# A change to a kernel

A Trainium2 kernel in Tile. Each change is traced through the code before it is run; then its result is given, and at the end why.

## The inputs

From the reference program:

~~~python
D_MODEL = 1024
BATCH = 1
SEQ = 256
DEPTH = 2
GRID_W = 64
CTX_LEN = 256
HEAD_DIM = 64
A_HEADS = 4
A_KV_HEADS = 2
A_BLOCK = 128
A_WINDOW = 128
ROPE_BASE = 10000.0
SSD_HEADS = 8
SSD_HEAD_DIM = 64
SSD_INNER = SSD_HEADS * SSD_HEAD_DIM
SSD_GROUPS = 2
SSD_STATE = 64
SSD_CONV = 5
SSD_CHUNK = 128
SSD_CONV_DIM = SSD_INNER + 2 * SSD_GROUPS * SSD_STATE
NA_HEADS = 4
NA_WIN_ROWS = 8
NA_WIN_COLS = 16
A_WIDTH = A_HEADS * HEAD_DIM
NA_WIDTH = NA_HEADS * HEAD_DIM
D_MIX = A_WIDTH + SSD_INNER + NA_WIDTH
A_IN = (A_HEADS + 2 * A_KV_HEADS) * HEAD_DIM
SSD_IN = SSD_INNER + SSD_CONV_DIM + 2 * SSD_HEADS
NA_IN = 3 * NA_WIDTH
N_IN = A_IN + SSD_IN + NA_IN
MOE_GROUPS = 4
MOE_EXPERTS = 8
MOE_TOPK = 2
D_EXPERT = 256
N_MOD = 6
RMS_EPS = 1e-6
NEG_INF = -1e30
kernel_name = 'hybrid_parallel_heads_diffusion_trunk'
F32 = jnp.float32
~~~

The reference program's inputs, by name, type and shape:

~~~text
x: float32 [1, 256, 1024]
c: float32 [1, 1024]
ctx: float32 [1, 256, 1024]
c_ctx: float32 [1024]
w_mod: float32 [2, 1024, 6144]
b_mod: float32 [2, 6144]
g_mix: float32 [2, 1024]
w_in: float32 [2, 1024, 2576]
attn_sink: float32 [2, 4]
ssd_conv_w: float32 [2, 5, 768]
ssd_conv_b: float32 [2, 768]
ssd_dt_bias: float32 [2, 2, 8]
ssd_a_log: float32 [2, 2, 8]
ssd_d: float32 [2, 8]
ssd_norm_g: float32 [2, 512]
na_rpb: float32 [2, 4, 15, 31]
w_out: float32 [2, 1024, 1024]
g_ffn: float32 [2, 1024]
w_router_group: float32 [2, 1024, 4]
b_router_group: float32 [2, 4]
w_router_expert: float32 [2, 1024, 32]
b_router_expert: float32 [2, 32]
w_exp_gate: float32 [2, 4, 8, 1024, 256]
w_exp_up: float32 [2, 4, 8, 1024, 256]
w_exp_down: float32 [2, 4, 8, 256, 1024]
g_final: float32 [1024]
~~~

## The kernel

This version passes the check below. Parts that the changes do not touch are left out, as marked.

~~~python
from contextlib import ExitStack
import concourse.bass as bass
import concourse.tile as tile
from concourse import mybir
from concourse._compat import with_exitstack
F32 = mybir.dt.float32
FR = mybir.dt.float32r
BF = mybir.dt.bfloat16
I32 = mybir.dt.int32
AF = mybir.ActivationFunctionType
ALU = mybir.AluOpType
AX = mybir.AxisListType
PSUM = bass.MemoryType.PSUM
DRAM = bass.MemoryType.DRAM
P = 128
D = 1024
KD = 8
EPS = 1e-6
BIGIDX = float(1 << 20)
SLOTS = 64
NEXP = 32
def _columns(*widths):
    out, n = {}, 0
    for name, w in widths:
        out[name] = (n, w)
        n += w
    return out, n
_CCOLS, NCC = _columns(("ident", 128), ("iota", 128), ("iota16", 16), ("w4", 4), ("w8", 8), ("hlc", 12))
_MCOLS, NMC = _columns(("triLE", 128), ("triGE", 128), ("sf", 128), ("sb", 128), ("ones", 128), ("cos", 256),
                       ("sin", 256))
@with_exitstack
def backbone(ctx: ExitStack, tc, I, out, dbg=None):
    nc = tc.nc
    V, S, G, T = nc.vector, nc.scalar, nc.gpsimd, nc.tensor
    def dump(name, ap):
        if dbg is not None and name in dbg:
            nc.scalar.dma_start(dbg[name], ap)
    per = ctx.enter_context(tc.tile_pool(name="per", bufs=1))
    ring = ctx.enter_context(tc.tile_pool(name="ring", bufs=1))
    o1 = ctx.enter_context(tc.tile_pool(name="o1", bufs=1))
    psum = ctx.enter_context(tc.tile_pool(name="psum", bufs=1, space=PSUM))
    dram = ctx.enter_context(tc.tile_pool(name="dram", bufs=1, space=DRAM))
    BANKS = {"mm": 2, "sp": 2, "tp": 1, "ys": 1, "sd": 1, "mod": 1}
    def ps(tag, shape=(P, 512)):
        return psum.tile(list(shape), F32, tag=tag, name=tag, bufs=BANKS[tag])
    NRING = 3
    NRING2 = (11, 12)
    def unit(src):
        n = src.shape[-1]
        t = ring.tile([P, 2048], F32, tag="w", name="w", bufs=NRING)
        nc.sync.dma_start(t[:, :n], src)
        return t
    def bcast_row(tile_, src, eng=nc.scalar):
        eng.dma_start(tile_, bass.AP(tensor=src.tensor, offset=src.offset, ap=[[0, P]] + list(src.ap)[-1:]))
    X = per.tile([P, 4, D], F32, name="X")
    cst = per.tile([P, NCC], F32, name="cst")
    onesb = per.tile([P, P], BF, name="onesb")
    sbb = per.tile([P, P], BF, name="sbb")
    gmx = per.tile([P, 2, 2, KD], F32, name="gmx")
    ssx = per.tile([P, 4, 2], F32, name="ssx")
    nhalf = per.tile([P, 4], F32, name="nhalf")
    V.memset(nhalf, -0.5)
    V.memset(onesb, 1.0)
    def C(name):
        o, n = _CCOLS[name]
        return cst[:, o:o + n]
    ident = C("ident")
    modrow = dram.tile([2, 2, 4, D], F32, name="modrow")
    h2d = dram.tile([512, D], F32, name="h2d")
    MD = {}
    def mod_setup(pool):
        cc = pool.tile([P, KD, 32], F32, name="cc")
        bm = pool.tile([24, 512], F32, name="bm")
        cin = pool.tile([P, 3, KD, 2], F32, name="cin")
# ... lines 75 to 79 left out
        nc.scalar.dma_start(gmx, I["gmix"])
        V.memset(cc, 0.0)
        V.tensor_scalar_mul(cin[:, 1], cin[:, 0], 0.5)
        S.activation(cin[:, 2], cin[:, 1], AF.Tanh)
        V.scalar_tensor_tensor(cc[:, :, 0:2], cin[:, 2], 1.0, cin[:, 1], op0=ALU.add, op1=ALU.mult)
        MD.update(cc=cc, bm=bm, pool=pool)
    mcols = {}
    def mod_gen(l, q, load):
        p = ps("mod")
        for k in range(KD):
            for h in range(2):
                w = load(I["wmod"][l, q, k, h], k % 2)
                for g in range(4):
                    T.matmul(p[32 * g:32 * g + 32, h * 256:(h + 1) * 256], MD["cc"][:, k, :], w[:, g * 256:(g + 1) * 256],
                             start=(k == 0 and h == 0), stop=False)
                if (k, h) != (KD - 1, 1):
                    yield
        for g in range(4):
            r = l * 12 + q * 4 + g
            T.matmul(p[32 * g:32 * g + 32, :], ident[0:24, r:r + 1].to_broadcast([24, 32]), MD["bm"],
                     start=False, stop=True)
        msb = MD["pool"].tile([P, 512], F32, tag="msb", name="msb", bufs=1)
        V.tensor_copy(msb, p)
        mc = per.tile([P, 2, KD, 2], F32, name=f"mc{l}{q}")
        p = ps("mod", (P, 4, 4, 32))
        for c in range(4):
            T.transpose(p[:, c].rearrange("p g r -> p (g r)"), msb[:, c * P:(c + 1) * P], ident)
        for g in range(4):
            V.tensor_copy(mc[:, g // 2, (g % 2) * 4:(g % 2) * 4 + 4, :], p[:, :, g, 0:2])
        if q != 1:
            ac = per.tile([P, KD, 2], F32, name=f"ac{l}{q}")
            V.scalar_tensor_tensor(ac, mc[:, 1 if q == 0 else 0], 1.0,
                                   gmx[:, q // 2, l, :, None].to_broadcast([P, KD, 2]), op0=ALU.add, op1=ALU.mult)
            mcols[l, q // 2, "a"] = ac
        if q != 2:
            mcols[l, q, "b"] = mc[:, q]
        if q > 0:
            for g in range(4):
                dst = modrow[l, :, 2 * q + g // 2 - 2, (g % 2) * 512:(g % 2) * 512 + 512]
                nc.scalar.dma_start(dst, msb[32 * g:32 * g + 2])
        yield
    def chain(*gens):
        for g in gens:
            yield from g
    def row(l, j, m, tile_):
        bcast_row(tile_, modrow[l, j, m - 2], nc.sync)
    def rstd_of(pool, ss, n, cnt):
        ms = pool.tile([P, cnt], F32, tag="ms", name="ms")
        rs = pool.tile([P, cnt], F32, tag="rs", name="rs")
        V.tensor_scalar(ms, ss, 1.0 / n, EPS, op0=ALU.mult, op1=ALU.add)
        G.tensor_tensor(rs, ms, nhalf[:, 0:cnt], op=ALU.pow)
        return rs
    ncopy = [0]
    def pcopy(dst, src):
        ncopy[0] += 1
        if ncopy[0] % 2:
            S.copy(dst, src)
        else:
            V.tensor_copy(dst, src)
    def squares(t, hv):
        S.activation(ps("sp"), X[:, t, hv * 512:(hv + 1) * 512], AF.Square, accum_out=ssx[:, t, hv:hv + 1])
    def wunit(l, u):
        if (l, u) in pre:
            return pre.pop((l, u))
        return unit(I["win"][l, u])
    pre = {}
    def mixers(l, mods, first_mods):
        need_ctx = l == 0
        NTK = 512
        nq = NTK if need_ctx else 256
        with ExitStack() as es:
            big = es.enter_context(tc.tile_pool(name=f"abig{l}", bufs=1))
            tp = es.enter_context(tc.tile_pool(name=f"atmp{l}", bufs=1))
            sm = es.enter_context(tc.tile_pool(name=f"asm{l}", bufs=6))
            if l == 0:
                mod_setup(tp)
            cstm = big.tile([P, NMC], F32, name="cstm")
            identb = big.tile([P, P], BF, name="identb")
            mb = big.tile([P, 2, P], BF, name="mb")
# ... lines 159 to 161 left out
            def M_(name):
                o, n = _MCOLS[name]
                return cstm[:, o:o + n]
# ... lines 165 to 167 left out
            def s2(shape, name):
                return tp.tile([P] + shape, F32, tag="s2", name=name, bufs=6)
            def t4(shape, name):
                return tp.tile([P] + shape, F32, tag="t4", name=name, bufs=4)
            def t2(shape, name):
                return tp.tile([P] + shape, F32, tag="t2", name=name, bufs=5)
            xh = big.tile([P, KD, NTK], FR, name="xh")
            xl = big.tile([P, KD, NTK], FR, name="xl")
            late = l == 0
            def modulate(ks, s, x_, eng=V):
                seg = slice(s * 256, (s + 1) * 256)
                V.tensor_copy(xh[:, ks, seg], x_)
                eng.tensor_tensor(xl[:, ks, seg], x_, xh[:, ks, seg].bitcast(F32), op=ALU.subtract)
            def normalised(ts, xn):
                s1 = sm.tile([P, 4], F32, tag="ss", name="s1")
                n = len(ts)
                V.tensor_tensor(s1[:, 0:n], ssx[:, ts[0]:ts[0] + n, 0], ssx[:, ts[0]:ts[0] + n, 1], op=ALU.add)
                rs = rstd_of(sm, s1[:, 0:n], D, n)
                for i, t in enumerate(ts):
                    if n == 4 and t == 2:
                        S.activation(xn[i], X[:, t, :], AF.Copy, scale=rs[:, i:i + 1])
                    else:
                        V.tensor_scalar_mul(xn[i], X[:, t, :], rs[:, i:i + 1])
            def transposed(k2, s, xn):
                p = ps(("sp", ("ys", "sd")[s])[k2 % 2], (P, 2, 256))
                for kk in range(2):
                    for i in range(2):
                        k = k2 * 2 + kk
                        T.transpose(p[:, kk, i * P:(i + 1) * P], xn[i][:, k * P:(k + 1) * P], ident)
                return p
            def split(w, n, eng=V):
                wh = tp.tile([P, 1024], FR, tag="wh", name="wh", bufs=2)[:, :n]
                wl = tp.tile([P, 1024], FR, tag="wl", name="wl", bufs=2)[:, :n]
                S.copy(wh, w)
                eng.tensor_tensor(wl, w, wh.bitcast(F32), op=ALU.subtract)
                return wh, wl
            class Tiles:
                def __init__(self, order):
                    self.order, self.w, self.ahead = list(order), {}, None
                    self.fetch()
                def fetch(self):
                    if not self.order:
                        self.ahead = None
                        return
                    u, ti = self.order.pop(0)
                    if u not in self.w:
                        self.w = {u: wunit(l, u)}
                    self.ahead = split(self.w[u][:, ti * 1024:(ti + 1) * 1024], 1024,
                                       G if l == 1 and (u, ti) == (0, 0) else V)
                def next(self):
                    wh, wl = (a.rearrange("p (k m) -> p k m", k=KD) for a in self.ahead)
                    self.fetch()
                    p = ps("mm")
                    for k in range(KD):
                        T.matmul(p, wh[:, k], xh[:, k], start=(k == 0), stop=False)
                        T.matmul(p, wh[:, k], xl[:, k], start=False, stop=False)
                        T.matmul(p, wl[:, k], xh[:, k], start=False, stop=(k == KD - 1))
                    return p
            def first_tiles():
                return Tiles((u, i) for u in range(3) for i in range(2))
            if late:
                xf = o1.tile([P, KD, NTK], F32, tag="oT", name="xf")
# ... lines 230 to 239 left out
                for k in range(KD):
                    for s in range(2):
                        seg = slice(s * 256, (s + 1) * 256)
                        if s:
                            S.activation(xf[:, k, seg], xf[:, k, seg], AF.Identity, bias=bc[:, k, s:s + 1],
                                         scale=ac[:, k, s:s + 1])
                        else:
                            V.tensor_scalar(xf[:, k, seg], xf[:, k, seg], ac[:, k, s:s + 1], bc[:, k, s:s + 1],
                                            op0=ALU.mult, op1=ALU.add)
                        modulate(slice(k, k + 1), s, xf[:, k:k + 1, seg])
                tl = first_tiles()
            else:
                tl = first_tiles()
                xn = o1.tile([P, 4, D], F32, tag="oT", name="xn")
                normalised(range(4), [xn[:, t] for t in range(4)])
                ac, bc = mcols[l, 0, "a"], mcols[l, 0, "b"]
                for k2 in range(4):
                    for s in range(2):
                        p = transposed(k2, s, [xn[:, 2 * s], xn[:, 2 * s + 1]])
                        x_ = s2([2, 256], "xf")
                        for kk in range(2):
                            k = 2 * k2 + kk
                            if s and kk:
                                V.tensor_scalar(x_[:, kk], p[:, kk], ac[:, k, s:s + 1], bc[:, k, s:s + 1],
                                                op0=ALU.mult, op1=ALU.add)
                            else:
                                S.activation(x_[:, kk], p[:, kk], AF.Identity, bias=bc[:, k, s:s + 1],
                                             scale=ac[:, k, s:s + 1])
                        modulate(slice(2 * k2, 2 * k2 + 2), s, x_, V if s else G)
            cw = big.tile([P, 6, 5], F32, name="cw")
            cb = big.tile([P, 6], F32, name="cb")
            dcol = big.tile([P, 4], F32, name="dcol")
            gcol = big.tile([P, 4], F32, name="gcol")
            dtb = big.tile([P, 16], F32, name="dtb")
            alg = big.tile([P, 16], F32, name="alg")
            snk = big.tile([P, 4], F32, name="snk")
# ... lines 276 to 286 left out
            def wN(ws, n, outs):
                def part(i):
                    w = ws[i // 2][:, (i % 2) * 2 * n:(i % 2 + 1) * 2 * n]
                    return [a.rearrange("p (k m) -> p k m", k=2) for a in split(w, 2 * n)]
                ahead = part(0)
                for i in range(4):
                    wh, wl = ahead
                    if i < 3:
                        ahead = part(i + 1)
                    for t, p in enumerate(outs):
                        tok = slice(t * P, (t + 1) * P)
                        for k2 in range(2):
                            k = 2 * i + k2
                            T.matmul(p[:, :n], xh[:, k, tok], wh[:, k2], start=(k == 0), stop=False)
                            T.matmul(p[:, :n], xh[:, k, tok], wl[:, k2], start=False, stop=False)
                            T.matmul(p[:, :n], xl[:, k, tok], wh[:, k2], start=False, stop=(k == KD - 1))
            xc = big.tile([P, 6, NTK], F32, name="xc")
            for ct in range(6):
                ns = 1 if (ct == 5 and not need_ctx) else 2
                n = 256 * ns
                p = tl.next()
# ... lines 308 to 322 left out
            vt = big.tile([P, 4, 384], F32, name="vt")
            dt = big.tile([P, 4, 16], F32, name="dt")
            wn = [wunit(l, 3), wunit(l, 4)]
            u0 = big.tile([P, 4, 16], F32, name="u0")
            outs = [ps("mm"), ps("mm"), ps("sp"), ps("sp")]
# ... lines 328 to 332 left out
            ab = sm.tile([P, 4, 16], F32, tag="sp0", name="ab", bufs=1)
            ee = sm.tile([P, 4, 16], F32, tag="sp1", name="ee", bufs=1)
            e2 = sm.tile([P, 4, 16], F32, tag="sp2", name="e2", bufs=1)
            q = sm.tile([P, 4, 16], F32, tag="sp3", name="q", bufs=1)
# ... lines 337 to 348 left out
            av = big.tile([P, 4, 16], F32, name="av")
            V.tensor_tensor(av, dt, alg[:, None, :].to_broadcast([P, 4, 16]), op=ALU.mult)
            dump(f"dt{l}", dt)
            p = ps("sd")
# ... lines 353 to 355 left out
            wd = big.tile([P, 2, 4, 8], F32, name="wd")
            tot = big.tile([P, 4, 2, 4], F32, name="tot")
            S.activation(wd, p[:, 0:64].rearrange("p (d t h) -> p d t h", d=2, t=4), AF.Exp)
            V.tensor_tensor(wd, wd, dt.rearrange("p t (d h) -> p d t h", d=2), op=ALU.mult)
            pt = p[:, 64:128].rearrange("p (t d g h) -> p t d g h", t=4, d=2, g=2)
            for g in range(2):
                S.activation(tot[64 * g:64 * g + 64], pt[64 * g:64 * g + 64, :, :, g, :], AF.Exp)
            xnat = big.tile([P, 4, 512], F32, name="xnat")
            Bn = big.tile([P, 4, P], F32, name="Bn")
            for t in range(4):
                p = ps("sd", (P, 4, P))
                for ct in range(4):
                    T.transpose(p[:, ct, :], xc[:, ct, t * P:(t + 1) * P], ident)
                pcopy(xnat[:, t, :], p.rearrange("p c n -> p (c n)"))
            pB = ps("sd", (P, 4, P))
# ... lines 371 to 374 left out
            def state(t, d):
                xd = s2([8, 64], "xd")
                for g in range(2):
                    V.tensor_tensor(xd[:, 4 * g:4 * g + 4], xnat[:, t].rearrange("p (c g n) -> p g c n", c=4, g=2)[:, g],
                                    wd[:, d, t, 4 * g:4 * g + 4, None].to_broadcast([P, 4, 64]), op=ALU.mult)
                p = ps("sd")
                for g in range(2):
                    T.matmul(p[64 * g:64 * g + 64, 0:256], Bn[:, t, 64 * g:64 * g + 64],
                             xd[:, 4 * g:4 * g + 4, :].rearrange("p h n -> p (h n)"), start=True, stop=True)
                return p[:, 0:256].rearrange("p (h n) -> p h n", h=4)
            prev = {}
            def advance(st0, t, d, st, name):
                o = big.tile([P, 4, 64], F32, name=name)
                V.tensor_tensor(o, st0, tot[:, t, d, :, None].to_broadcast([P, 4, 64]), op=ALU.mult)
                V.tensor_tensor(o, o, st, op=ALU.add)
                return o
            cf = big.tile([P, 4, 64], F32, name="cf")
            V.tensor_copy(cf, state(2, 0))
            cbk = big.tile([P, 4, 64], F32, name="cbk")
# ... lines 394 to 400 left out
            oT = o1.tile([P, 8, 512], F32, tag="oT", name="oT")
            def ssd_chunk(t):
                tok = slice(t * P, (t + 1) * P)
                M = {}
# ... lines 405 to 414 left out
                    p = ps("sd", (P, 4, P))
# ... lines 416 to 422 left out
                for g in range(2):
                    rows = slice(64 * g, 64 * g + 64)
                    p = ps("sd", (P, 4, P))
                    T.matmul(p, sf, M[g][:, 0], start=True, stop=False)
                    T.matmul(p, sb, M[g][:, 1], start=False, stop=True)
                    E = s2([4, P], "E")
# ... lines 429 to 435 left out
                    pc = ps("sd")
# ... lines 437 to 440 left out
                psY = ps("ys", (P, 4, P))
# ... lines 442 to 454 left out
            def silu_half(dst, p, n):
                zh = s2([512], "zh")
                S.activation(zh[:, :n], p[:, :n], AF.Copy, scale=0.5)
                th = s2([512], "zt")
                S.activation(th[:, :n], p[:, :n], AF.Tanh, scale=0.5)
                V.scalar_tensor_tensor(dst, th[:, :n], 1.0, zh[:, :n], op0=ALU.add, op1=ALU.mult)
            def z_tile(i, p):
                silu_half(oT[:, 2 + i, :], p, NTK)
            def natural(u, post):
                ws = [wunit(l, u), wunit(l, u + 1)]
                outs = [ps("mm"), ps("mm")]
# ... lines 466 to 469 left out
                    tr = ps("tp", (P, 4, P))
# ... lines 471 to 475 left out
            def z_post(y, p):
                silu_half(y, p, 512)
                return [oT[:, 2:6, :]]
            def q_post(y, p):
                S.activation(y, p, AF.Copy, scale=0.125)
                return [oT[:, 0:2, :], oT[:, 6:8, :]]
            def ssd_gate(s):
                seg = slice(s * 256, (s + 1) * 256)
                pn = ps("sd")
# ... lines 485 to 496 left out
                pb = ps("sd")
# ... lines 498 to 500 left out
                for ct in range(4):
                    V.scalar_tensor_tensor(oT[:, 2 + ct, seg], oT[:, 2 + ct, seg], gcol[:, ct:ct + 1], pb[:, 0:256],
                                           op0=ALU.mult, op1=ALU.mult)
            def rope(x_):
                sh = s2([256], "sh")
                V.stream_shuffle(sh, x_, [i ^ 16 for i in range(32)])
                V.tensor_tensor(sh, sh, M_("sin"), op=ALU.mult)
                V.tensor_tensor(x_, x_, M_("cos"), op=ALU.mult)
                V.tensor_tensor(x_, x_, sh, op=ALU.add)
            def attn_pair(kT, seg, voff, oidx, sinks=None, wmask=False, bias=None):
# ... lines 511 to 513 left out
                PT = [t4([4, 256], "PT") for _ in range(2)]
                for qb in range(2):
# ... lines 516 to 519 left out
                        sp = ps("sp")
# ... lines 521 to 523 left out
                    for hf in range(2):
# ... lines 525 to 530 left out
                        mx = sm.tile([P, 1], F32, tag="mx", name="mx")
# ... lines 532 to 537 left out
                        l_ = sm.tile([P, 1], F32, tag="l", name="l_")
                        S.activation(pr[:, :n], sp[:, :n], AF.Exp, bias=mx, accum_out=l_)
                        if sinks is not None:
                            es_ = sm.tile([P, 1], F32, tag="es", name="es_")
# ... lines 542 to 545 left out
                        tr = ps("tp", (P, 4, P))
# ... lines 547 to 549 left out
                po = ps("tp")
# ... lines 551 to 555 left out
            kA = big.tile([P, NTK], F32, name="kA")
            kN = big.tile([P, 2, NTK], F32, name="kN")
# ... lines 558 to 560 left out
            def attn_A(i):
                attn_pair(kA, 0, (0, 64), i, sinks=(i, 2 + i), wmask=True)
                if need_ctx:
                    attn_pair(kA, 1, (0, 64), i, sinks=(i, 2 + i))
            def attn_N(i):
                nb = []
                for hf in range(2):
                    b_ = t2([2, 256], "nb")
                    nc.scalar.dma_start(b_, I["nab"][l, 2 * i + hf])
                    nb.append(b_)
                vo = (128 + 128 * i, 128 + 128 * i + 64)
                attn_pair(kN[:, i], 0, vo, 6 + i, bias=nb)
                if need_ctx:
                    attn_pair(kN[:, i], 1, vo, 6 + i)
            def q_tile(i, p):
                S.activation(oT[:, i, :], p, AF.Copy, scale=0.125)
            if need_ctx:
                tl = Tiles([(5, 0), (5, 1), (6, 0), (6, 1), (7, 0), (7, 1), (8, 0), (8, 1), (9, 0), (9, 1), (10, 0)])
                def tile_():
                    p = tl.next()
                    mods(3)
                    return p
# ... lines 583 to 618 left out
    def projection_and_experts(l, oT):
        nt = 4 if l == 0 else 2
        nj = 2 if l == 0 else 1
        with ExitStack() as es:
            big = es.enter_context(tc.tile_pool(name=f"bbig{l}", bufs=1))
            tmp = es.enter_context(tc.tile_pool(name=f"btmp{l}", bufs=1))
            sm = es.enter_context(tc.tile_pool(name=f"bsm{l}", bufs=2))
            rt = es.enter_context(tc.tile_pool(name=f"brt{l}", bufs=1))
            ring2 = es.enter_context(tc.tile_pool(name=f"ring2{l}", bufs=1))
            def t4(shape, name, dtype=F32):
                return tmp.tile([P] + shape, dtype, tag="t4", name=name, bufs=4)
            def ab(name):
                return tmp.tile([P, D], F32, tag="ab", name=name, bufs=4)
            cnt = [0]
            def eunit(src, rest=False):
                c = cnt[0]
                cnt[0] += 1
                if not rest and (c < NRING or 4 <= c < 90 and (89 - c) % (NRING + NRING2[l]) < NRING):
                    return unit(src)
                t = ring2.tile([P, 2048], F32, tag="w2", name="w2", bufs=NRING2[l])
                nc.sync.dma_start(t, src)
                return t
            wo = [eunit(I["wout"][l, i]).rearrange("p (k n) -> p k n", k=4) for i in range(4)]
            gr = []
            for j in range(nj):
                g_ = big.tile([P, D], F32, tag="gr", name="gr", bufs=nj)
                row(l, j, 2, g_)
                gr.append(g_)
            wr = big.tile([P, KD, 36], F32, name="wr")
            nc.sync.dma_start(wr, I["wr"][l])
            br = big.tile([P, 36], F32, name="br")
            bcast_row(br, I["br"][l], nc.sync)
            iotk = big.tile([P, nt * P], F32, name="iotk")
# ... lines 652 to 657 left out
            for j in range(0 if on_pe else nj):
                a_, b_ = ab("a2"), ab("b2")
                row(l, j, 4, a_)
                row(l, j, 3, b_)
                V.scalar_tensor_tensor(a_, a_, 1.0, gf, op0=ALU.add, op1=ALU.mult)
                a2.append(a_)
                b2.append(b_)
            wra, lb = [], []
            for j in range(nj):
                w_ = big.tile([P, KD, 36], F32, name=f"wra{j}")
                V.tensor_tensor(w_, wr, mcols[l, 1, "a"][:, :, j:j + 1].to_broadcast([P, KD, 36]), op=ALU.mult)
                p = ps("tp")
                for k in range(KD):
                    T.matmul(p[:, 0:36], mcols[l, 1, "b"][:, k, j:j + 1].to_broadcast([P, P]), wr[:, k, :],
                             start=(k == 0), stop=(k == KD - 1))
                l_ = big.tile([P, 36], F32, name=f"lb{j}")
# ... lines 674 to 676 left out
            def rtile(shape, name, dtype=F32):
                return rt.tile([P] + shape, dtype, name=name)
            hlc = C("hlc").rearrange("p (t c) -> p t c", t=4)
            L = rtile([nt, 36], "L")
# ... lines 681 to 688 left out
            if on_pe:
                SV = rtile([nt, 16], "SV")
                h2h = big.tile([P, nt, D], FR, name="h2h")
                h2l = big.tile([P, nt, D], FR, tag="h2l", name="h2l")
# ... lines 693 to 697 left out
            G.memset(base[32:33, :, 16:32], 512.0)
            def over(x_, *shape):
                return x_.to_broadcast([P] + list(shape))
            def small(shape, name):
                return sm.tile([P] + shape, F32, tag=name, name=name, bufs=1)
            def first_max(src, w, shape, m_, o_):
                c_ = small(shape[:2], "fc")
                wb = over(C(w)[:, None, None, :], *shape)
                V.tensor_reduce(m_, src, axis=AX.X, op=ALU.max)
                V.tensor_tensor(o_, src, over(m_[:, :, :, None], *shape), op=ALU.is_equal)
                V.tensor_tensor(o_, o_, wb, op=ALU.mult)
                V.tensor_reduce(c_, o_, axis=AX.X, op=ALU.max)
                V.tensor_tensor(o_, wb, over(c_[:, :, :, None], *shape), op=ALU.is_equal)
# ... lines 711 to 713 left out
                pp = ps("ys")[:, 0:32 * n].rearrange("p (t e) -> p t e", t=n)
# ... lines 715 to 735 left out
            def table(A_, t0, t1):
                n = t1 - t0
                ts = slice(t0, t1)
                for k in range(2):
                    V.tensor_tensor(A_[:, k, ts], over(C("iota")[:, None, :], n, P), over(pos[:, ts, k:k + 1], n, P),
                                    op=ALU.is_equal)
                if on_pe:
                    sv = small([n, 16], "sv")
                    V.tensor_tensor(SV[:, ts], O16[:, ts, 0], over(pos[:, ts, 0:1], n, 16), op=ALU.mult)
                    V.tensor_tensor(sv, O16[:, ts, 1], over(pos[:, ts, 1:2], n, 16), op=ALU.mult)
                    V.tensor_tensor(SV[:, ts], SV[:, ts], sv, op=ALU.add)
            def slots(A_, src, dst, bank):
                p = ps(bank)
                for t in range(nt):
                    for k in range(2):
                        T.matmul(p[:, 0:48], A_[:, k, t], src[:, k, t].rearrange("p c n -> p (c n)"),
                                 start=(k == 0 and t == 0), stop=(k == 1 and t == nt - 1))
                V.tensor_reduce(dst, p[:, 0:48].rearrange("p (c n) -> p n c", c=3), axis=AX.X, op=ALU.add)
            def weights():
# ... lines 755 to 768 left out
                V.tensor_copy(wp[:, :, 1], wr_)
                V.tensor_tensor(wr_, wr_, wp[:, :, 1], op=ALU.subtract)
                V.tensor_copy(wp[:, :, 2], wr_)
                for k in range(2):
                    V.tensor_tensor(Bw[:, k], over(O16[:, :, k, None, :], nt, 3, 16),
                                    over(wp[:, :, :, k:k + 1], nt, 3, 16), op=ALU.mult)
            def project(t, hv):
                cs = slice(hv * 512, (hv + 1) * 512)
                p = ps("mm")
                for k in range(KD):
                    T.matmul(p, oT[:, k, t * P:(t + 1) * P], wo[2 * hv + k // 4][:, k % 4, :],
                             start=(k == 0), stop=(k == KD - 1))
                V.tensor_tensor(p, p, gr[t // 2][:, cs], op=ALU.mult)
                V.tensor_tensor(X[:, t, cs], X[:, t, cs], p, op=ALU.add)
                squares(t, hv)
            for t in range(nt):
                project(t, 0)
            for t in range(nt):
                project(t, 1)
                j = t // 2
                xT = t4([KD, P], "xT")
                for k4 in range(2):
                    p = ps("sp", (P, 4, P))
                    for k in range(4):
                        T.transpose(p[:, k, :], X[:, t, (k4 * 4 + k) * P:(k4 * 4 + k + 1) * P], ident)
                    pcopy(xT[:, k4 * 4:k4 * 4 + 4, :], p)
                p = ps("tp")
                for k in range(KD):
                    T.matmul(p[:, 0:36], xT[:, k, :], wra[j][:, k, :], start=(k == 0), stop=(k == KD - 1))
                s1 = sm.tile([P, 1], F32, tag="s1", name="s1")
# ... lines 799 to 815 left out
            A1 = sm.tile([P, 2, nt, P], BF, tag="st", name="A1")
# ... lines 817 to 819 left out
            pp = ps("tp")
# ... lines 821 to 825 left out
            for j in range(nj):
                g_ = big.tile([P, D], F32, tag="gr", name="g2", bufs=nj)
                row(l, j, 5, g_)
                g2.append(g_)
            xg_ = o1.tile([P, 4, D], F32, tag="oT", name="xg_", bufs=1)
            if not on_pe:
                for i in range(4):
                    G.memset(xg_[:, i, :], 0.0)
            def fetch_tokens(itok, p_):
                if p_ < 16:
                    G.indirect_dma_start(xg_[:, p_ % 4, :], None, h2d[0:nt * P, :],
                                         bass.IndirectOffsetOnAxis(ap=itok[:, p_:p_ + 1], axis=0),
                                         bounds_check=nt * P - 1, oob_is_err=False)
            def moe_round(first):
                A_ = A1
                if not first:
                    A_ = sm.tile([P, 2, nt, P], BF, tag="st", name="A_")
                    table(A_, 0, nt)
                tokv = sm.tile([P, 16], F32, tag="tokv", name="tokv")
                slots(A_, Bc, tokv, "ys")
                if not on_pe:
                    itok = sm.tile([P, 16], I32, tag="itok", name="itok")
# ... lines 848 to 852 left out
                wsl = sm.tile([P, 16], F32, tag="wsl", name="wsl")
                slots(A_, Bw, wsl, "sd")
                if nj == 2:
                    isx = sm.tile([P, 16], F32, tag="isx", name="isx")
                    isc = sm.tile([P, 16], F32, tag="isc", name="isc")
# ... lines 858 to 864 left out
                def gather_pe(q):
                    a_, b_ = mcols[l, 1, "a"], mcols[l, 1, "b"]
                    sel = sm.tile([P, nt, 2, P], FR, tag="selg", name="sel_", bufs=1)
# ... lines 868 to 873 left out
                        pq = ps("sp", (P, 2, 2 * P))
# ... lines 875 to 884 left out
                    return [xT[:, :, 0:P], xT[:, :, P:2 * P]]
                def gather_dma(p_):
                    xT = ab("xT").rearrange("p (k n) -> p k n", k=KD)
                    for k4 in range(2):
                        pq = ps("sp", (P, 4, P))
                        for k in range(4):
                            kk = k4 * 4 + k
                            T.transpose(pq[:, k, :], xg_[:, p_ % 4, kk * P:(kk + 1) * P], ident)
                        pcopy(xT[:, k4 * 4:k4 * 4 + 4, :], pq)
                    fetch_tokens(itok, p_ + 4)
                    return xT
                last = [None]
                def behind(i_):
                    if last[0] is not None:
                        tc.add_manual_dep(i_.ins, last[0].ins.name,
                                          mybir.DependencyInfo(mybir.DependencyClass.NoSync, mybir.DependencyReason.DATA),
                                          reason="order on the tensor engine")
                    last[0] = i_
                def gate_up(ph, xT, ws, ks):
                    for k in ks:
                        for e in range(2):
                            behind(T.matmul(ph[64 * e:64 * e + 64, :], xT[:, k, 64 * e:64 * e + 64],
                                            ws[e][k // 4][:, (k % 4) * 512:(k % 4 + 1) * 512],
                                            start=(k == 0), stop=(k == KD - 1)))
                def silu_up(ph):
                    th = sm.tile([P, 256], F32, tag="hth", name="hth", bufs=1)
                    S.activation(th, ph[:, 0:256], AF.Tanh, scale=0.5)
                    hg = sm.tile([P, 256], F32, tag="hg", name="hg", bufs=1)
                    V.scalar_tensor_tensor(hg, th, 1.0, ph[:, 0:256], op0=ALU.add, op1=ALU.mult)
                    V.scalar_tensor_tensor(hg, hg, 0.5, ph[:, 256:512], op0=ALU.mult, op1=ALU.mult)
                    return hg
                def gate_rows(p_):
                    if nj == 1:
                        return g2[0]
                    gs_ = ab("gs_")
                    S.activation(gs_, g2[1], AF.Copy, scale=isc[:, p_:p_ + 1])
                    V.scalar_tensor_tensor(gs_, g2[0], isx[:, p_:p_ + 1], gs_, op0=ALU.mult, op1=ALU.add)
                    return gs_
                def hidden(hg):
                    pq = ps("mm", (P, 2, P))
                    for f in range(2):
                        behind(T.transpose(pq[:, f, :], hg[:, f * P:(f + 1) * P], ident))
                    hT_ = sm.tile([P, 2, P], F32, tag="hT", name="hT_")
                    pcopy(hT_, pq)
                    return hT_
                def down(p_, hT_, ws, gs_):
# ... lines 931 to 933 left out
                        py = ps(("ys", "sd")[hv])
# ... lines 935 to 943 left out
                    st_ = sm.tile([P, nt * P], FR, tag="st", name="st_")
                    V.tensor_scalar(st_, iotk, tokv[:, p_:p_ + 1], None, op0=ALU.is_equal)
                    return yh, yl, st_
                def combine(ys, ts, last=False):
                    for t0 in range(ts[0], ts[-1] + 1, 2):
                        part = [(t, hv, ps((("mod", "tp"), ("ys", "sd"))[t % 2][hv]))
# ... lines 950 to 962 left out
                xTs, y, now = {}, None, None
                def gather(p_):
                    if p_ in xTs or p_ > 15:
                        return
                    if on_pe:
                        xTs[p_], xTs[p_ + 1] = gather_pe(p_ // 2)
                    else:
                        xTs[p_] = gather_dma(p_)
                gather(0)
                for p_ in range(16):
                    ws = [[], []]
                    for i in range(3):
                        for e in range(2):
                            ws[e].append(eunit(I["wexp"][l, p_ + 16 * e, i], not first))
                    gs_ = gate_rows(p_)
                    ph = ps("mm")
                    gate_up(ph, xTs[p_], ws, range(KD // 2))
                    if y:
                        combine([y], range(nt // 2, nt))
# ... lines 982 to 993 left out
            if l == 1:
                gl = big.tile([P, nt, D], F32, tag="h2l", name="gl")[:, 0]
                bcast_row(gl, I["gfin"], nc.sync)
            if l == 0:
                pre.update({(1, u): wunit(1, u) for u in range(NRING)})
# ... lines 999 to 1004 left out
            if l == 1:
                for t in range(2):
                    s1 = sm.tile([P, 1], F32, tag="s1", name="s1")
# ... lines 1008 to 1010 left out
                    for hv in range(2):
                        cs = slice(hv * 512, (hv + 1) * 512)
                        V.scalar_tensor_tensor(o[:, cs], X[:, t, cs], rs, gl[:, cs], op0=ALU.mult, op1=ALU.mult)
                        nc.sync.dma_start(out[0, t * P:(t + 1) * P, cs], o[:, cs])
    def mload(src, alt):
        t = MD["pool"].tile([P, 1024], F32, tag="m", name="m", bufs=2)
        nc.sync.dma_start(t, src)
        return t
    def mload0(src, alt):
        return unit(src) if alt else mload(src, alt)
    def first_mods(pool):
        for _ in mod_gen(0, 0, mload0):
            pass
    rest = chain(*(mod_gen(l, q, mload) for l, q in ((0, 1), (0, 2), (1, 0), (1, 1), (1, 2))))
    def mods(n):
        for _ in range(n):
            next(rest, None)
    for l in range(2):
        oT = mixers(l, mods, first_mods)
# ... lines 1030 to 1033 left out
    def put(name, a):
        t, (o, n) = (c, _CCOLS[name]) if name in _CCOLS else (m, _MCOLS[name])
        t[:, o:o + n] = a
# ... lines 1037 to 1062 left out
        tok = tt * P + np.arange(P)
# ... lines 1064 to 1068 left out
def _pack(inputs):
# ... lines 1070 to 1073 left out
    L = 2
# ... lines 1075 to 1085 left out
    def hcols(base, h):
        return np.arange(base + 64 * h, base + 64 * h + 64)
    def pair(base, a, b):
        return np.concatenate([hcols(base, a), hcols(base, b)])
    perm = np.concatenate([pair(0, i, 4 + i) for i in range(4)])
    xs = [X0 + perm[128 * i:128 * (i + 1)] for i in range(4)]
    BC = [np.arange(X0 + 512, X0 + 640), np.arange(X0 + 640, X0 + 768)]
# ... lines 1093 to 1100 left out
    def put_tiles(l, u, tiles):
        for i, cols in enumerate(tiles):
            wi[l, u, :, i * 1024:(i + 1) * 1024] = w[l][:, cols].reshape(KD, P, P).transpose(1, 0, 2).reshape(P, 1024)
    def put_natural(l, u, cols):
        n = len(cols)
        for h in range(2):
            wi[l, u + h, :, :4 * n] = w[l][h * 512:(h + 1) * 512, cols].reshape(4, P, n).transpose(1, 0, 2).reshape(P, 4 * n)
# ... lines 1108 to 1151 left out
def kernel(**inputs):
# ... lines 1153 to 1158 left out
    arrays, I = {}, {}
    for name, a in _pack(inputs).items():
        arrays[f"in_{name}_dram"] = a
        I[name] = nc.dram_tensor(f"in_{name}_dram", a.shape, _mybir.dt.from_np(a.dtype), kind="ExternalInput").ap()
    out = nc.dram_tensor("out_0_dram", (1, 256, D), _mybir.dt.from_np(_np.dtype("float32")), kind="ExternalOutput").ap()
# ... lines 1164 to 1168 left out
~~~

## The check

Each version is built for the chip and then run in the instruction-level simulator with its race detector on. The run must end, and the outputs must be finite and agree with the reference within bounds. A version can fail by a data race, a semaphore race, a deadlock, NaN or inf, wrong values, a read of memory that it has not written, or a refusal by the build. The simulator fills memory that was never written with NaN and refuses most reads of bytes that still belong to an earlier tile. Tile gives a tile its slot at its first write; tiles of one tag take their slots in the order in which the code first writes them, while other ready work may be reordered; a deadlock over slots is found when the kernel is built.

## Change 1, to the kernel above

~~~diff
--- before.py
+++ after.py
@@ -43,11 +43,13 @@
     BANKS = {"mm": 2, "sp": 2, "tp": 1, "ys": 1, "sd": 1, "mod": 1}
     def ps(tag, shape=(P, 512)):
         return psum.tile(list(shape), F32, tag=tag, name=tag, bufs=BANKS[tag])
-    NRING = 3
-    NRING2 = (11, 12)
-    def unit(src):
+    RING = {"w": 3, "x4": 4, "sp": 2, "xn": 1, "m": 1}
+    NRING2 = (3, 4)
+    def slot(tag, dtype=F32):
+        return ring.tile([P, 2048], dtype, tag=tag, name=tag, bufs=RING[tag])
+    def unit(src, tag="w"):
         n = src.shape[-1]
-        t = ring.tile([P, 2048], F32, tag="w", name="w", bufs=NRING)
+        t = slot(tag)
         nc.sync.dma_start(t[:, :n], src)
         return t
     def bcast_row(tile_, src, eng=nc.scalar):
@@ -82,7 +84,7 @@
         V.tensor_scalar_mul(cin[:, 1], cin[:, 0], 0.5)
         S.activation(cin[:, 2], cin[:, 1], AF.Tanh)
         V.scalar_tensor_tensor(cc[:, :, 0:2], cin[:, 2], 1.0, cin[:, 1], op0=ALU.add, op1=ALU.mult)
-        MD.update(cc=cc, bm=bm, pool=pool)
+        MD.update(cc=cc, bm=bm, pool=pool, m=slot("m"), n=0)
     mcols = {}
     def mod_gen(l, q, load):
         p = ps("mod")
@@ -137,7 +139,7 @@
         else:
             V.tensor_copy(dst, src)
     def squares(t, hv):
-        S.activation(ps("sp"), X[:, t, hv * 512:(hv + 1) * 512], AF.Square, accum_out=ssx[:, t, hv:hv + 1])
+        S.activation(ps("mod"), X[:, t, hv * 512:(hv + 1) * 512], AF.Square, accum_out=ssx[:, t, hv:hv + 1])
     def wunit(l, u):
         if (l, u) in pre:
             return pre.pop((l, u))
@@ -171,13 +173,16 @@
                 return tp.tile([P] + shape, F32, tag="t4", name=name, bufs=4)
             def t2(shape, name):
                 return tp.tile([P] + shape, F32, tag="t2", name=name, bufs=5)
-            xh = big.tile([P, KD, NTK], FR, name="xh")
-            xl = big.tile([P, KD, NTK], FR, name="xl")
+            xh_, xl_ = ([slot("x4", FR).rearrange("p (k n) -> p k n", k=4) for _ in range(2)] for _ in range(2))
+            def xh(k, ts=slice(0, NTK), n=1):
+                return xh_[k // 4][:, k % 4:k % 4 + n, ts]
+            def xl(k, ts=slice(0, NTK), n=1):
+                return xl_[k // 4][:, k % 4:k % 4 + n, ts]
             late = l == 0
-            def modulate(ks, s, x_, eng=V):
+            def modulate(k, n, s, x_, eng=V):
                 seg = slice(s * 256, (s + 1) * 256)
-                V.tensor_copy(xh[:, ks, seg], x_)
-                eng.tensor_tensor(xl[:, ks, seg], x_, xh[:, ks, seg].bitcast(F32), op=ALU.subtract)
+                V.tensor_copy(xh(k, seg, n), x_)
+                eng.tensor_tensor(xl(k, seg, n), x_, xh(k, seg, n).bitcast(F32), op=ALU.subtract)
             def normalised(ts, xn):
                 s1 = sm.tile([P, 4], F32, tag="ss", name="s1")
                 n = len(ts)
@@ -196,8 +201,7 @@
                         T.transpose(p[:, kk, i * P:(i + 1) * P], xn[i][:, k * P:(k + 1) * P], ident)
                 return p
             def split(w, n, eng=V):
-                wh = tp.tile([P, 1024], FR, tag="wh", name="wh", bufs=2)[:, :n]
-                wl = tp.tile([P, 1024], FR, tag="wl", name="wl", bufs=2)[:, :n]
+                wh, wl = (a[:, :n] for a in slot("sp", FR).rearrange("p (a n) -> a p n", a=2))
                 S.copy(wh, w)
                 eng.tensor_tensor(wl, w, wh.bitcast(F32), op=ALU.subtract)
                 return wh, wl
@@ -219,9 +223,9 @@
                     self.fetch()
                     p = ps("mm")
                     for k in range(KD):
-                        T.matmul(p, wh[:, k], xh[:, k], start=(k == 0), stop=False)
-                        T.matmul(p, wh[:, k], xl[:, k], start=False, stop=False)
-                        T.matmul(p, wl[:, k], xh[:, k], start=False, stop=(k == KD - 1))
+                        T.matmul(p, wh[:, k], xh(k)[:, 0], start=(k == 0), stop=False)
+                        T.matmul(p, wh[:, k], xl(k)[:, 0], start=False, stop=False)
+                        T.matmul(p, wl[:, k], xh(k)[:, 0], start=False, stop=(k == KD - 1))
                     return p
             def first_tiles():
                 return Tiles((u, i) for u in range(3) for i in range(2))
@@ -246,7 +250,7 @@
                         else:
                             V.tensor_scalar(xf[:, k, seg], xf[:, k, seg], ac[:, k, s:s + 1], bc[:, k, s:s + 1],
                                             op0=ALU.mult, op1=ALU.add)
-                        modulate(slice(k, k + 1), s, xf[:, k:k + 1, seg])
+                        modulate(k, 1, s, xf[:, k:k + 1, seg])
                 tl = first_tiles()
             else:
                 tl = first_tiles()
@@ -265,7 +269,7 @@
                             else:
                                 S.activation(x_[:, kk], p[:, kk], AF.Identity, bias=bc[:, k, s:s + 1],
                                              scale=ac[:, k, s:s + 1])
-                        modulate(slice(2 * k2, 2 * k2 + 2), s, x_, V if s else G)
+                        modulate(2 * k2, 2, s, x_, V if s else G)
             cw = big.tile([P, 6, 5], F32, name="cw")
             cb = big.tile([P, 6], F32, name="cb")
             dcol = big.tile([P, 4], F32, name="dcol")
@@ -297,9 +301,9 @@
                         tok = slice(t * P, (t + 1) * P)
                         for k2 in range(2):
                             k = 2 * i + k2
-                            T.matmul(p[:, :n], xh[:, k, tok], wh[:, k2], start=(k == 0), stop=False)
-                            T.matmul(p[:, :n], xh[:, k, tok], wl[:, k2], start=False, stop=False)
-                            T.matmul(p[:, :n], xl[:, k, tok], wh[:, k2], start=False, stop=(k == KD - 1))
+                            T.matmul(p[:, :n], xh(k, tok)[:, 0], wh[:, k2], start=(k == 0), stop=False)
+                            T.matmul(p[:, :n], xh(k, tok)[:, 0], wl[:, k2], start=False, stop=False)
+                            T.matmul(p[:, :n], xl(k, tok)[:, 0], wh[:, k2], start=False, stop=(k == KD - 1))
             xc = big.tile([P, 6, NTK], F32, name="xc")
             for ct in range(6):
                 ns = 1 if (ct == 5 and not need_ctx) else 2
@@ -360,7 +364,7 @@
             pt = p[:, 64:128].rearrange("p (t d g h) -> p t d g h", t=4, d=2, g=2)
             for g in range(2):
                 S.activation(tot[64 * g:64 * g + 64], pt[64 * g:64 * g + 64, :, :, g, :], AF.Exp)
-            xnat = big.tile([P, 4, 512], F32, name="xnat")
+            xnat = slot("xn").rearrange("p (t n) -> p t n", t=4)
             Bn = big.tile([P, 4, P], F32, name="Bn")
             for t in range(4):
                 p = ps("sd", (P, 4, P))
@@ -629,16 +633,41 @@
                 return tmp.tile([P] + shape, dtype, tag="t4", name=name, bufs=4)
             def ab(name):
                 return tmp.tile([P, D], F32, tag="ab", name=name, bufs=4)
-            cnt = [0]
-            def eunit(src, rest=False):
+            R2 = NRING2[l]
+            ahead = (R2 - 1) * ["w2"] + (2 - nt // 2) * 2 * ["w"]
+            first_turn = ahead + ["sp", "sp", "x4", "x4"] + ["x4", "x4", "w", "w2", "xn", "m"] + (nt // 2 - 1) * 2 * ["w"]
+            last_turn = 3 * ["w"] + 2 * ["sp"] + 4 * ["x4"] + ["xn", "m"] + R2 * ["w2"]
+            turn = len(last_turn)
+            fetched, cnt = {}, [0]
+            def w2(dtype=F32):
+                return ring2.tile([P, 2048], dtype, tag="w2", name="w2", bufs=R2)
+            def eunit(p_, i, e, rest=False):
+                if (p_, i, e) in fetched:
+                    return fetched.pop((p_, i, e))
+                src = I["wexp"][l, p_ + 16 * e, i]
                 c = cnt[0]
                 cnt[0] += 1
-                if not rest and (c < NRING or 4 <= c < 90 and (89 - c) % (NRING + NRING2[l]) < NRING):
-                    return unit(src)
-                t = ring2.tile([P, 2048], F32, tag="w2", name="w2", bufs=NRING2[l])
+                if rest:
+                    tag = last_turn[3 + c % (turn - 3)]
+                elif l == 0 and c >= 96 - turn:
+                    tag = last_turn[c - 96]
+                else:
+                    tag = first_turn[c % turn]
+                if tag != "w2":
+                    return unit(src, tag)
+                t = w2()
                 nc.sync.dma_start(t, src)
                 return t
-            wo = [eunit(I["wout"][l, i]).rearrange("p (k n) -> p k n", k=4) for i in range(4)]
+            def prefetch(n):
+                for c in range(cnt[0], cnt[0] + n):
+                    key = (c // 6, c % 6 // 2, c % 2)
+                    fetched[key] = eunit(*key)
+            wo = [unit(I["wout"][l, i], ("xn", "m", "w", "w")[i]) for i in range(4)]
+            wh, wl = [], []
+            for i, tags in enumerate((("sp", "sp"), ("x4", "x4"), ("x4", "x4"), ("w", "w2"))):
+                for x_, tag in zip((wh, wl), tags):
+                    x_.append(w2(FR) if tag == "w2" else slot(tag, FR))
+            wo, wh, wl = ([w.rearrange("p (k n) -> p k n", k=4) for w in x_] for x_ in (wo, wh, wl))
             gr = []
             for j in range(nj):
                 g_ = big.tile([P, D], F32, tag="gr", name="gr", bufs=nj)
@@ -772,19 +801,51 @@
                 for k in range(2):
                     V.tensor_tensor(Bw[:, k], over(O16[:, :, k, None, :], nt, 3, 16),
                                     over(wp[:, :, :, k:k + 1], nt, 3, 16), op=ALU.mult)
-            def project(t, hv):
+            ow = nt * P
+            nk = 2048 // ow
+            def split_w(i):
+                for k in range(4):
+                    S.copy(wh[i][:, k], wo[i][:, k])
+                    (V, G)[i % 2].tensor_tensor(wl[i][:, k], wo[i][:, k], wh[i][:, k].bitcast(F32), op=ALU.subtract)
+            def split_o(k0, tags):
+                h_, l_ = (slot(t_, FR).rearrange("p (k n) -> p k n", k=nk) for t_ in tags)
+                for k in range(k0, k0 + nk):
+                    o_ = oT[:, k, 0:ow]
+                    S.copy(h_[:, k - k0], o_)
+                    V.tensor_tensor(l_[:, k - k0], o_, h_[:, k - k0].bitcast(F32), op=ALU.subtract)
+                    op[k] = h_[:, k - k0], l_[:, k - k0]
+            def product(p, t, hv, k):
+                a_, b_ = (x_[:, t * P:(t + 1) * P] for x_ in op[k])
+                h_, w_ = (x_[2 * hv + k // 4][:, k % 4, :] for x_ in (wh, wl))
+                T.matmul(p, a_, h_, start=(k == 0), stop=False)
+                T.matmul(p, a_, w_, start=False, stop=False)
+                T.matmul(p, b_, h_, start=False, stop=(k == KD - 1))
+            def residual(p, t, hv):
                 cs = slice(hv * 512, (hv + 1) * 512)
-                p = ps("mm")
-                for k in range(KD):
-                    T.matmul(p, oT[:, k, t * P:(t + 1) * P], wo[2 * hv + k // 4][:, k % 4, :],
-                             start=(k == 0), stop=(k == KD - 1))
                 V.tensor_tensor(p, p, gr[t // 2][:, cs], op=ALU.mult)
                 V.tensor_tensor(X[:, t, cs], X[:, t, cs], p, op=ALU.add)
                 squares(t, hv)
+            op = {}
+            split_w(0)
+            split_w(1)
+            split_o(0, ("xn", "m"))
+            split_w(2)
+            split_w(3)
+            if nk < KD:
+                split_o(nk, ("w", "w"))
+            prefetch(len(ahead))
+            pt = [ps(("mm", "mm", "ys", "sd")[t]) for t in range(nt)]
+            for k in range(KD):
+                for t in range(nt):
+                    product(pt[t], t, 0, k)
             for t in range(nt):
-                project(t, 0)
+                residual(pt[t], t, 0)
+            prefetch(4)
             for t in range(nt):
-                project(t, 1)
+                p = ps("mm")
+                for k in range(KD):
+                    product(p, t, 1, k)
+                residual(p, t, 1)
                 j = t // 2
                 xT = t4([KD, P], "xT")
                 for k4 in range(2):
@@ -973,7 +1034,7 @@
                     ws = [[], []]
                     for i in range(3):
                         for e in range(2):
-                            ws[e].append(eunit(I["wexp"][l, p_ + 16 * e, i], not first))
+                            ws[e].append(eunit(p_, i, e, not first))
                     gs_ = gate_rows(p_)
                     ph = ps("mm")
                     gate_up(ph, xTs[p_], ws, range(KD // 2))
@@ -995,7 +1056,7 @@
                 gl = big.tile([P, nt, D], F32, tag="h2l", name="gl")[:, 0]
                 bcast_row(gl, I["gfin"], nc.sync)
             if l == 0:
-                pre.update({(1, u): wunit(1, u) for u in range(NRING)})
+                pre.update({(1, u): wunit(1, u) for u in range(RING["w"])})
             nr = nc.values_load(nri[0:1, 0:1], min_val=0, max_val=7)
             with tc.If(nr > 0):
                 with tc.For_i(0, nr):
@@ -1013,7 +1074,8 @@
                         V.scalar_tensor_tensor(o[:, cs], X[:, t, cs], rs, gl[:, cs], op0=ALU.mult, op1=ALU.mult)
                         nc.sync.dma_start(out[0, t * P:(t + 1) * P, cs], o[:, cs])
     def mload(src, alt):
-        t = MD["pool"].tile([P, 1024], F32, tag="m", name="m", bufs=2)
+        MD["n"] += 1024
+        t = MD["m"][:, MD["n"] % 2048:MD["n"] % 2048 + 1024]
         nc.sync.dma_start(t, src)
         return t
     def mload0(src, alt):
~~~

### Trace

Step 1, the diff in order.
- Ring: `RING` gives tags w 3, x4 4, sp 2, xn 1, m 1, each [P,2048] of 4 bytes (8 KiB). `NRING2` falls to (3, 4).
- `mod_setup`/`mload`: one "m" tile, used as two halves of 1024.
- `squares`: scratch bank moves from "sp" to "mod".
- `xh`, `xl`: two x4 tiles each, reached through functions; `modulate` takes (k, n).
- `split`: wh and wl are halves of one "sp" tile.
- `Tiles.next`, `wN`: operands become `xh(k)[:, 0]`, `xl(k, tok)[:, 0]`.
- `xnat`: the xn slot.
- `eunit`: new tag schedule, `prefetch`, `fetched`.
- Projection: `wo` split into FR `wh`, `wl`; `oT` split into `op`; three matmuls per k; banks mm, mm, ys, sd for half 0.
- `pre` uses `RING["w"]`.

Step 2, space. Mixers, layer 0: before, ring 24 KiB, xh and xl 32, wh/wl 4×4 = 16, xnat 8, m 2×4 = 8, which is 88 KiB. After, 11 slots × 8 = 88. Experts, layer 0: 24+88 = 112 against 88+24 = 112; layer 1: 24+96 = 120 against 88+32 = 120. Mixers in layer 1 keep the 8 KiB of m, but layer 0 carries m too, plus cc, bm, cin and msb. The printed sums fit as before.

Step 3, x4 in the mixers. The generator yields `xh_` = [a, b], `xl_` = [c, d]. First writes run a (k=0), c, then b (k=4), d: four tiles, four slots. For n=2, k is 0, 2, 4, 6, so k%4+2 ≤ 4 and no slice crosses a tile. `xh(k)[:, 0]` is [P,512], `xh(k, tok)[:, 0]` is [P,128]; `x_` of [P,1,256] or [P,2,256] matches `xh(k, seg, n)`.

Step 4, `split`. "p (a n) -> a p n" with a=2 gives two [P,1024] views; `a[:, :n]` keeps n = 800 or 1024. Does unpacking a generator over an access pattern work? It needs iteration that stops after two. No printed line iterates an access pattern elsewhere, so this rests on the builder and stays an open, small risk. Two sp tiles live at once (current and ahead) is what `fetch` before the matmuls needs: two slots.

Step 5, "m". `MD["n"]` goes 1024, 2048, 3072, so offsets are 1024, 0, 1024. A DMA into a half waits for the matmuls that read it through Tile's access history. `w[:, g*256:(g+1)*256]` reaches 1024, all written if the `wmod` piece is 1024 wide, as the old [P,1024] tile required. Does a mod load survive into the projection, where `wo[1]` takes m? `msb` still comes from the mixers' pool, and the 80 yields had to end inside it already; the old m was in that pool too.

Step 6, `squares` in "mod". `mod_gen` holds its bank across yields, but the generators are spent by the projection. In the projection each square's tile has one ACT write and no reader. In `combine` the bank is (even t, hv 0); a square of X there must follow the add that reads that bank, so it waits on an earlier instruction. `combine`'s lines are partly left out.

Step 7, slots of the projection, layer 0.
- xn: `wo[0]`, then op-high; m: `wo[1]`, then op-low. `split_w(0)` and `split_w(1)` are the last readers of `wo[0]`, `wo[1]` and come before `split_o(0, ("xn", "m"))`.
- w: `wo[2]`, `wo[3]`, then `wh[3]` first written in `split_w(3)`, then two tiles of `split_o(4, ("w", "w"))`, whose slots free when `split_w(2)` and `split_w(3)` have read `wo`.
- w2: `wl[3]`, then two prefetches: three of three.
- sp: `wh[0]`, `wl[0]`; x4: `wh[1]`, `wl[1]`, `wh[2]`, `wl[2]`.
`prefetch(4)` wants sp, sp, x4, x4. Half 0 reads index 2*0 + k//4, that is 0 and 1, exactly those four, and is coded before the prefetch. Half 1 uses 2 and 3, in x4, x4, w, w2: the next tags of `first_turn`, followed by xn, m and w, w of the operands. All waits point backward.

Step 8, layer 1: ow = 256, nk = 8, so one xn/m pair holds all eight k and the second `split_o` is skipped. `ahead` is 3 w2 + 2 w: w2 has 4 slots with `wl[3]`, and the two w come after `wo[2]`, `wo[3]` are split. Lengths: layer 0 first turn 2+4+6+2 = 14, last turn 3+2+4+2+3 = 14; layer 1 5+4+6 = 15, and 15.

Step 9, expert loads. `prefetch` keys (c//6, c%6//2, c%2) equal the loop's (p_, i, e), and `cnt` rises inside `eunit`; six (nine in layer 1) are later popped, so loading resumes at c = 6 or 9. A middle trip: p_=13 has c=78..83, tags w, w2, xn, m, w, w, three w in three slots. The change falls at c=82, index -14, w. c=84 needs the slot of c=78, read in p_=13's gate. Layer 0 ends on w2, w2, w2 with w last used at 82..84, freeing it for `pre`. Extra rounds use `last_turn[3 + c % 11]`, which never touches w, so the three `pre` tiles survive. `down` is partly left out; tags of any six consecutive loads never exceed the slots.

Step 10, arithmetic. `product` sums oh·wh, oh·wl, ol·wh, start only at k=0's first, stop at k=7's last. Four interleaved groups lie in four separate banks. The Trainium skill's PSUM page warns that a first-matmul flag clears the whole 2 KiB bank over the written quadrants; one group per bank keeps this harmless. Each operand is [P,128] stationary and [P,512] moving, written by S, V or G into FR as in the mixers. GpSimd touches SBUF only, and `V.tensor_tensor(p, p, gr)` has one PSUM input, as the same page demands.

Step 11, readiness of bytes: `wh[i]`, `wl[i]` are filled for all four k, `op[k]` for all eight k before the first product; `oT[:, k, 0:ow]` covers the tokens formerly read. `xg_` takes oT's slot after the splits.

Step 12, weighing. No printed line gives a slot cycle, an unwritten read or a wrong operand. The riskiest new access is `prefetch(4)` into sp and x4, closed by half 0's products being the last readers of `wh[0]`, `wh[1]`, `wl[0]`, `wl[1]`. Remaining doubts are the iteration in `split` and the unseen lines. The forecast is a pass.

Verdict before the run: it passes the check (chance of passing: 77 in 100).

### Result

The version passed the check.

## Why change 1 passed

A near version deadlocked:

~~~text
DeadlockException: Deadlock detected!
Tile xn_9061 (needed by I-9062, InstDMACopy from kernel.py::53) is waiting for a slot of tag 'xn' (without tag= or offset=, a tile's tag is its name) of pool 'ring' (bufs=1); all of that tag's slots are held by xn_8539.
Tile m_9063 (needed by I-9064, InstDMACopy from kernel.py::53) is waiting for a slot of tag 'm' (without tag= or offset=, a tile's tag is its name) of pool 'ring' (bufs=1); all of that tag's slots are held by m_8540.
[cut]
~~~

From that version to this one:

~~~diff
--- before.py
+++ after.py
@@ -692,5 +692,4 @@
                 a2.append(a_)
                 b2.append(b_)
-            prefetch(len(ahead))
             wra, lb = [], []
             for j in range(nj):
@@ -835,4 +834,5 @@
             if nk < KD:
                 split_o(nk, ("w", "w"))
+            prefetch(len(ahead))
             pt = [ps(("mm", "mm", "ys", "sd")[t]) for t in range(nt)]
             for k in range(KD):
~~~

The place most likely to break was the position of `prefetch(len(ahead))` in layer 1. There `nt` is 2, so `ahead` is three "w2" and two "w", while "w" has three slots. `wo[2]` and `wo[3]` hold two of them, and `wh[3]` is also tagged "w". In this version `split_w(3)` writes `wh[3]` into the third slot. The two prefetched "w" tiles come later and take the slots of `wo[2]` and `wo[3]`, which are free once split.

The near version put the prefetch before the splits. Its first "w" load, key (0, 1, 1), takes the third slot and keeps it until the matmuls of the trip `p_` = 0, which come after the projection. The second takes the slot of `wo[2]`. `wh[3]` is then left waiting for `wo[3]`, which `split_w(3)` itself must finish reading. That is a cycle.

The message shows its tail: "xn" and "m" loads waiting on `xn_8539` and `m_8540`. These are likely the `op` pair of `split_o(0, ("xn", "m"))`, held because half 1 of the projection never gets `wh[3]`. The "w" entry is likely in the part that was cut. In layer 0 `ahead` has no "w", so that layer would not close this cycle. The deciding rule, slots given at first write in code order within a tag, comes from the stated check.

On a chip. No chip run of this version is shown, and a pass in the simulator leaves that open.

The trace in hindsight. The forecast was right. Steps 7 and 8 decided it: step 7 places `wh[3]` third in "w", and step 8 says that the two prefetched "w" tiles "come after `wo[2]`, `wo[3]` are split". Step 12 named `prefetch(4)` as the riskiest access; the near run shows that the order of `prefetch(len(ahead))` was the tighter point.

One claim of step 9 is false: "tags of any six consecutive loads never exceed the slots" does not hold where an extra round begins. In layer 0 the loads c=93 to 95 take `last_turn[-3]` to `last_turn[-1]` and c=96 to 98 take `last_turn[11]` to `last_turn[13]`, which makes six "w2" tiles for three slots. It does no harm, because the later three wait only for readers of the round before, which come earlier in the code. 

The pass settles the doubt of step 4, that the rearranged "sp" tile unpacks into two views. The width 800 in step 4 rested on the unprinted `wN` call, step 5 on the unprinted width of the `wmod` piece, step 6 on `combine`, and step 9 on `down`, all left out in part or whole.

To carry over. When prefetches share a tag with tiles that a later step must still write, list that tag's first writes in code order for each layer. Check that no prefetch held until after that step takes the slot which the step's own output needs.
